# A change to a kernel

A Trainium2 kernel in raw Bass. Each change is traced through the code before it is run; then its result is given, and at the end why.

## The inputs

From the reference program:

~~~python
D_MODEL = 1024
BATCH = 1
SEQ = 512
DEPTH = 1
DEC_BATCH = 1
DEC_SEQ = 32
PAST_LEN = 1024
CHUNK = 64
D_MIX = D_MODEL
D_MLSTM = D_MIX // 2
D_RET = D_MIX - D_MLSTM
H_M = 4
H_R = 4
DH_M = D_MLSTM // H_M
DH_R = D_RET // H_R
D_FF = ((8 * D_MODEL // 3 + 255) // 256) * 256
D_IN = 4 * D_MLSTM + 4 * D_RET + 2 * H_M
ROPE_BASE = 10000.0
EPS = 1e-6
GN_EPS = 1e-5
LOG_GAMMA = np.log(1.0 - 2.0 ** (-5.0 - np.arange(H_R))).astype(np.float32)
kernel_name = "hymba_mlstm_retention_macaron_stream_step"
_drawn_inputs = setup_inputs
def setup_inputs(seed: int = 0) -> dict:
    key = jax.random.key(seed)
    ks = jax.random.split(key, 24)
    nrm = jax.random.normal
    gain = lambda k, d: 1.0 + 0.02 * nrm(k, (DEPTH, d), jnp.float32)
    b_gates = jnp.concatenate([
        0.1 * nrm(ks[10], (DEPTH, H_M), jnp.float32),
        jnp.linspace(3.0, 6.0, H_M, dtype=jnp.float32)[None, :] + 0.1 * nrm(ks[11], (DEPTH, H_M), jnp.float32)], axis=-1)
    return {
        "x_prompt": nrm(ks[0], (BATCH, SEQ, D_MODEL), jnp.float32),
        "x_sample": nrm(ks[1], (DEC_BATCH, DEC_SEQ, D_MODEL), jnp.float32),
        "state_mlstm_C": 0.1 * nrm(ks[2], (DEPTH, DEC_BATCH, H_M, DH_M, DH_M), jnp.float32),
        "state_mlstm_n": 0.1 * nrm(ks[3], (DEPTH, DEC_BATCH, H_M, DH_M), jnp.float32),
        "state_mlstm_m": 0.5 * nrm(ks[4], (DEPTH, DEC_BATCH, H_M), jnp.float32),
        "state_ret_R": 0.1 * nrm(ks[5], (DEPTH, DEC_BATCH, H_R, DH_R, DH_R), jnp.float32),
        "g_ffn1": gain(ks[6], D_MODEL),
        "w_ffn1_gate": nrm(ks[7], (DEPTH, D_MODEL, D_FF), jnp.float32) * D_MODEL ** -0.5,
        "w_ffn1_up": nrm(ks[8], (DEPTH, D_MODEL, D_FF), jnp.float32) * D_MODEL ** -0.5,
        "w_ffn1_down": nrm(ks[9], (DEPTH, D_FF, D_MODEL), jnp.float32) * D_FF ** -0.5,
        "g_mix": gain(ks[12], D_MODEL),
        "w_in": nrm(ks[13], (DEPTH, D_MODEL, D_IN), jnp.float32) * D_MODEL ** -0.5,
        "b_gates": b_gates,
        "g_gn_mlstm": gain(ks[14], D_MLSTM),
        "g_gn_ret": gain(ks[15], D_RET),
        "w_out": nrm(ks[16], (DEPTH, D_MIX, D_MODEL), jnp.float32) * D_MIX ** -0.5,
        "g_ffn2": gain(ks[17], D_MODEL),
        "w_ffn2_gate": nrm(ks[18], (DEPTH, D_MODEL, D_FF), jnp.float32) * D_MODEL ** -0.5,
        "w_ffn2_up": nrm(ks[19], (DEPTH, D_MODEL, D_FF), jnp.float32) * D_MODEL ** -0.5,
        "w_ffn2_down": nrm(ks[20], (DEPTH, D_FF, D_MODEL), jnp.float32) * D_FF ** -0.5,
        "g_final": 1.0 + 0.02 * nrm(ks[21], (D_MODEL,), jnp.float32),
    }
def setup_inputs(seed=0):
    import zlib
    import numpy as np
    out = dict(_drawn_inputs(seed))
    spreads = {}
    factors = {'g_ffn1': 3.336, 'g_gn_mlstm': 8.0, 'g_gn_ret': 7.545, 'g_ffn2': 8.0, 'g_final': 2.743}
    for name, (base, spread) in spreads.items():
        noise = np.random.default_rng([zlib.crc32(name.encode()), seed]).standard_normal(out[name].shape)
        drawn = base * np.exp(spread * noise) if base else spread * noise
        out[name] = __import__('jax').numpy.asarray(drawn.astype(out[name].dtype))
    for name, factor in factors.items():
        out[name] = (out[name] * factor).astype(out[name].dtype)
    return out
~~~

## The kernel

This version passes the check below. Parts that the changes do not touch are left out, as marked.

~~~python
from contextlib import ExitStack
import numpy as np
import concourse.bass as bass
from concourse import mybir
ALU = mybir.AluOpType
ACT = mybir.ActivationFunctionType
F32 = mybir.dt.float32
F32R = mybir.dt.float32r
P = 128
H = 4
EPS = 1e-6
GN_EPS = 1e-5
# ... lines 13 to 15 left out
def shape_tables(tp, ts):
# ... lines 17 to 32 left out
    assert table.shape == (P, 2 * t + 8 * P + 8)
    return table
def hybrid_trunk_step(nc, x_prompt, x_sample, state_mlstm_C, state_mlstm_n, state_mlstm_m, state_ret_R,
# ... lines 36 to 39 left out
    TP, D = x_prompt.shape[1], x_prompt.shape[2]
    TS = x_sample.shape[1]
    T = TP + TS
    TH = T // 2
    DT = D // P
    F = w_ffn1_gate.shape[2]
    FT = F // P
    NC = TP // P
    CH = [slice(c * P, (c + 1) * P) for c in range(NC)] + [slice(TP, T)]
    V1 = P + 1
    assert D == 8 * P and T % 2 == 0 and TH <= 512 and TP == 512 and TS == 32
    STD = 4
    PAIRS = (range(0, 8), range(8, 18))
    FC, F0 = (12, FT - 12), (0, 12)
    DOWN_K = [[(0, 6), (6, 12)], [(0, 5), (5, FT - 12)]]
    UNITS_F, TILES_F = 2 * STD + 4 * DT, 2 * STD + 2 * DT
    U_F1 = 0
    U_GATE = U_F1 + UNITS_F
    U_IN = U_GATE + 1
    U_OUT = U_IN + 8 * H
    U_F2 = U_OUT + DT
    U_END = U_F2 + UNITS_F
# ... lines 62 to 67 stand in the diff
    LAST_COLS = [slice(2 * P, T), slice(0, 2 * P)]
    END_CHUNKS = [(2, 3, NC), (0,), (1,)]
    END_COLS = [slice(2 * P, T), slice(0, P), slice(P, 2 * P)]
    STEP_OF = {c: step for step, chunks in enumerate(END_CHUNKS) for c in chunks}
    DVE_COLS, ACT_COLS = slice(0, 5 * P), slice(5 * P, D)
    RAW = 4
    T_F1 = 0
    T_GATE = T_F1 + TILES_F
    T_IN = T_GATE + 1
    T_OUT = T_IN + 8 * H
    T_F2 = T_OUT + DT
    T_STD = (T_F1, T_F2)
    T_DOWN = [[t + 2 * STD + DT * c for c in range(2)] for t in T_STD]
    def down_unit(s):
        for n in range(2):
            for c in range(2):
                if U_DOWN[n][c] <= s < U_DOWN[n][c] + 2 * DT:
                    return n, c, s - U_DOWN[n][c]
# ... lines 86 to 105 left out
    with ExitStack() as ctx:
        at = {"next": -(-nc.sbuf_base // 32) * 32}
        def sb(name, shape, dt=F32):
            handle = nc.alloc_sbuf_tensor_at(name, shape, dt, offset=at["next"])
            at["next"] += -(-int(np.prod(shape[1:])) * 4 // 32) * 32
            return handle
        def sem(name):
            return ctx.enter_context(nc.semaphore(name))
        xT = sb("xT", [P, DT, T])
# ... lines 115 to 120 left out
        sq_sum, ident = sum_ident[:, 0:T], sum_ident[:, T:T + P]
# ... lines 122 to 125 left out
        w_gates = sb("w_gates", [P, DT, 2 * H])
        row_small = sb("row_small", [H, 16])
        G_FFN1, G_MIX, G_FFN2, G_FINAL, G_GN = (DT * n for n in range(5))
        xg_region = at["next"]
        xg_hi = sb("xg_hi", [P, DT, T], F32R)
        xg_lo = sb("xg_lo", [P, DT, T], F32R)
        xg_end = at["next"]
        at["next"] = xg_region
        y_tok = sb("y_tok", [P, NC + 1, D])
        x_gain = sb("x_gain", [P, 2, T])
        rms_tok = sb("rms_tok", [P, 2, NC + 1])
        rms_bias = sb("rms_bias", [P, NC + 1])
        assert at["next"] <= xg_end
        at["next"] = stage_region = xg_end
        x_tok = sb("x_tok", [P, NC + 1, D])
        gain_rows = sb("gain_rows", [5 * DT, P])
        x_squared = sb("x_squared", [P, D])
# ... lines 143 to 148 stand in the diff
        h_lo = sb("h_lo", [P, FC[0], T], F32R)
        gate_n = sq
        h_f = sb("h_f", [P, T])
        x_op_hi = sb("x_op_hi", [P, 3, KH, TH], F32R)
        x_op_lo = sb("x_op_lo", [P, 3, KH, TH], F32R)
        w_src = sb("w_src", [P, BLOCKS - 1, KH, P])
        kept_region = at["next"]
        kept = sb("kept", [P, 2, 4, TH])
        pair_gate = sq, rstd
        pair_h = h_f, sq_sum
        ffn_end = at["next"]
        at["next"] = kept_region + 4 * TH * 4
        gate_s = sb("gate_s", [P, T])
        gate_r = sb("gate_r", [P, T])
        assert at["next"] <= ffn_end
        at["next"] = xg_region
        x_late_hi = sb("x_late_hi", [P, 4, KH, TH], F32R)
        x_late_lo = sb("x_late_lo", [P, 4, KH, TH], F32R)
        assert at["next"] <= xg_end
        at["next"] = h_region + STD * T * 4
        x_hat = sb("x_hat", [P, DT, T])
        assert at["next"] <= h_region + FC[0] * T * 4
        at["next"] = h_region + (FC[0] + STD) * T * 4
        x_sum = sb("x_sum", [P, 4, KH, TH])
        assert at["next"] <= h_region + 2 * FC[0] * T * 4
# ... lines 174 to 184 left out
        assert at["next"] <= y_ret_end
# ... lines 186 to 212 left out
        assert at["next"] <= after_y_f
# ... lines 214 to 223 left out
        assert at["next"] <= nc.sbuf_usable_end, (at["next"], nc.sbuf_usable_end, ffn_end, mixer_end)
# ... lines 225 to 231 left out
        dense = [ctx.enter_context(nc.psum_tensor(f"dense{n}", [P, 2, 512], F32)) for n in range(2)]
        X = ctx.enter_context(nc.psum_tensor("core_banks", [P, 4, 512], F32))
# ... lines 234 to 246 left out
        def last_turn(c):
            return X[0:TS, 3, 0:P] if c == NC else X[:, 3, CH[c]] if c == 1 else X[:, 2, CH[c]]
# ... lines 249 to 280 left out
        x_loaded = [sem(f"x_loaded{c}") for c in range(NC + 1)]
        x_end_loaded = sem("x_end_loaded")
        gains_loaded = sem("gains_loaded")
        quarter_loaded = [[sem(f"quarter_loaded{n}_{q}") for q in range(2)] for n in range(2)]
        quarter_hi = [sem(f"quarter_hi{n}") for n in range(2)]
        quarter_lo = [sem(f"quarter_lo{n}") for n in range(2)]
        ones_ready = sem("ones_ready")
        consts_ready = sem("consts_ready")
        gains_ready = sem("gains_ready")
        gains_moved = sem("gains_moved")
        w_loaded = [sem(f"w_loaded{n}") for n in range(RAW)]
        gates_loaded = sem("gates_loaded")
        gate_slots_zeroed = sem("gate_slots_zeroed")
        w_hi_ready = sem("w_hi_ready")
        w_lo_ready = sem("w_lo_ready")
        unit_done = sem("unit_done")
        x_moved = sem("x_moved")
        x_taken = sem("x_taken")
        x_taken_act = sem("x_taken_act")
# ... lines 300 to 305 stand in the diff
        xg_hi_ready = sem("xg_hi_ready")
        xg_lo_ready = sem("xg_lo_ready")
        norm_sums = sem("norm_sums")
        norm_root = sem("norm_root")
        rstd_ready = sem("rstd_ready")
        silu_ready = sem("silu_ready")
        silu_scaled = sem("silu_scaled")
        h_hi_ready = sem("h_hi_ready")
        h_lo_ready = sem("h_lo_ready")
        table_loaded = sem("table_loaded")
        mixer_consts = sem("mixer_consts")
        state_loaded = sem("state_loaded")
        bm_hi_ready = sem("bm_hi_ready")
        bm_split_ready = sem("bm_split_ready")
        gates_biased = sem("gates_biased")
        gates_ln = sem("gates_ln")
        gate_rows_ready = sem("gate_rows_ready")
        gate_cols_moved = sem("gate_cols_moved")
# ... lines 324 to 380 left out
        pool_step = sem("pool_step")
        def chained(eng, s):
            count = [0]
            def link(ins):
                count[0] += 1
                ins.then_inc(s, 1)
                eng.wait_ge(s, count[0])
            return link
        def w_rows(w):
            return w[0].rearrange("(k p) n -> p k n", p=P)
        block = ctx.enter_context(nc.Block())
        @block.sync
        def _(sp):
            def load_x(c):
                if c == NC - 1:
                    sp.dma_start(x_tok[:, c, 0:D // 2], x_prompt[0, CH[c], 0:D // 2]).then_inc(x_loaded[c], 16)
                    sp.dma_start(x_tok[:, c, D // 2:D], x_prompt[0, CH[c], D // 2:D]).then_inc(x_end_loaded, 16)
# ... lines 398 to 404 stand in the diff
            load_x(2)
            def load_quarter(u, q):
                k = slice(q * DT // 4, (q + 1) * DT // 4)
                sp.dma_start(w_raw[:, u, k, :], w_rows((w_ffn1_gate, w_ffn1_up)[u])[:, k, 0:P]).then_inc(quarter_loaded[u][q], 16)
            load_quarter(0, 0)
            load_x(3)
            load_quarter(1, 0)
            load_quarter(0, 1)
            load_quarter(1, 1)
            sp.dma_start(w_raw[:, 0, DT // 2:DT, :], w_rows(w_ffn1_gate)[:, DT // 2:DT, 0:P]).then_inc(w_loaded[0], 16)
            sp.dma_start(w_raw[:, 1, DT // 2:DT, :], w_rows(w_ffn1_up)[:, DT // 2:DT, 0:P]).then_inc(w_loaded[1], 16)
            sp.dma_start(row_small[:, 0:1], b_gates[0, 0:H].rearrange("(h a) -> h a", a=1)).then_inc(gates_loaded, 16)
            sp.dma_start(row_small[:, 1:2], b_gates[0, H:2 * H].rearrange("(h a) -> h a", a=1)).then_inc(gates_loaded, 16)
            sp.dma_start(row_small[:, 2:3], state_mlstm_m[0, 0].rearrange("(h a) -> h a", a=1)).then_inc(gates_loaded, 16)
            def load(i, s, step, source, nk):
                if s >= RAW:
                    sp.wait_ge(w_lo_ready, s - RAW + 1 + step * i)
                sp.dma_start(w_raw[:, s % RAW, 0:nk, :], source).then_inc(w_loaded[s % RAW], 16)
            def load_pair(n, p, w):
# ... lines 424 to 427 left out
                for o, view in blocks:
                    if p - 2 in PAIRS[p >= PAIRS[1][0]]:
                        sp.wait_ge(block_lo, BLOCKS * (P_ - 2) + o + 1)
                    elif e == 0:
                        if p == 0:
                            sp.wait_ge(unit_done, U_STD[n] + 1)
                        else:
                            sp.wait_ge(block_lo, BLOCKS * (P_ - 2) + o + 1)
                    else:
                        sp.wait_ge(w_lo_ready, units_before(n, 0 if p == 1 else 1))
                    sp.dma_start(source(e, o), view).then_inc(block_loaded[e][o], 16)
            def load_down(n, c, u, w):
# ... lines 440 to 442 left out
                if u < RAW:
                    P_ = pair_index(n, PAIRS[c][-1])
                    sp.wait_ge(block_lo, BLOCKS * P_ + (2, BLOCKS, 6, 6)[s % RAW])
                load(0, s, 0, w[:, F0[c] + a:F0[c] + b, j * P:(j + 1) * P], b - a)
            def ffn(n, w_gate, w_up, w_down):
                gate_v, up_v, down_v = w_rows(w_gate), w_rows(w_up), w_rows(w_down)
                for u in range(0 if n else 2, 2 * STD):
                    load(0, U_STD[n] + u, 0, (gate_v, up_v)[u % 2][:, :, (u // 2) * P:(u // 2 + 1) * P], DT)
                    if n == 0 and u == 3:
                        sp.dma_start(w_gates[:, :, :], w_rows(w_in)[:, :, 8 * H * P:8 * H * P + 2 * H]).then_inc(gates_loaded, 16)
# ... lines 453 to 462 left out
            for h in range(2 * H):
# ... lines 464 to 466 left out
                if h == 0:
                    sp.wait_ge(unit_done, U_GATE)
                    sp.dma_start(table[:, :], tables[:, :]).then_inc(table_loaded, 16)
                    sp.dma_start(state_in[:, 0:H, 0:P], state_mlstm_C[0, 0].rearrange("h d e -> d h e")).then_inc(state_loaded, 16)
                    sp.dma_start(state_in[:, H:2 * H, 0:P], state_ret_R[0, 0].rearrange("h d e -> d h e")).then_inc(state_loaded, 16)
                    for hh in range(H):
                        sp.dma_start(state_in[:, hh, P:V1], state_mlstm_n[0, 0, hh].rearrange("(d a) -> d a", a=1)).then_inc(state_loaded, 16)
# ... lines 474 to 476 left out
            sp.wait_ge(states_ready, 2 * H)
            stores = 0
            for state, C_out, n_out, R_out in ((state_p, C_prompt, n_prompt, R_prompt), (state_s, C_sample, n_sample, R_sample)):
                sp.dma_start(C_out[0, 0].rearrange("h d e -> d h e"), state[:, 0:H, 0:P]).then_inc(stored, 16)
                sp.dma_start(R_out[0, 0].rearrange("h d e -> d h e"), state[:, H:2 * H, 0:P]).then_inc(stored, 16)
                for hh in range(H):
                    sp.dma_start(n_out[0, 0, hh].rearrange("(d a) -> d a", a=1), state[:, hh, P:V1]).then_inc(stored, 16)
                stores += 2 + H
            for out_m, t in ((m_prompt, M_OUT), (m_sample, M_OUT + 1)):
                sp.dma_start(out_m[0, 0].rearrange("(h a) -> h a", a=1), row_small[:, t:t + 1]).then_inc(stored, 16)
                stores += 1
            sp.wait_ge(stored, 16 * stores)
            ffn(1, w_ffn2_gate, w_ffn2_up, w_ffn2_down)
            for c in (2, 3, NC, 0, 1):
                sp.wait_ge(y_done[c], 1 if c >= 2 else 2)
                if c < NC:
                    sp.dma_start(y_prompt[0, CH[c], :], y_tok[:, c, :]).then_inc(stored, 16)
                else:
                    sp.dma_start(y_sample[0, :, :], y_tok[0:TS, c, :]).then_inc(stored, 16)
            sp.wait_ge(stored, 16 * (stores + NC + 1))
        @block.tensor
        def _(pe):
# ... lines 499 to 524 left out
            def tile_free(t, i=0, step=0):
                if t < 2:
                    pe.wait_ge(x_taken, len(X_BY_DVE) - 2 * (1 - t))
# ... lines 528 to 530 left out
            def norm_sums_of(n):
                if n:
                    pe.wait_ge(sq_added, DT * n)
                else:
                    pe.wait_ge(x_rstd_ready, 1)
                    out = whole(X[:, 0:2, :])
                    for c in range(NC + 1):
                        n_c = P if c < NC else TS
                        last = nc.tensor.transpose(out[:, CH[c]], x_rstd[0:n_c, c:c + 1].broadcast_to([n_c, P]), ident[0:n_c, 0:n_c])
# ... lines 540 to 658 left out
            def turn_out(i, j):
# ... lines 660 to 663 left out
                for c in range(NC):
                    nc.tensor.transpose(X[:, b, CH[c]], x_gain[:, j % 2, CH[c]], ident[:, :])
                nc.tensor.transpose(X[0:TS, b + 1, 0:P], x_gain[:, j % 2, TP:T], ident[:, :]).then_inc(out_turned, 1)
# ... lines 667 to 688 left out
            def column_sums(out, source, chunks):
                for c in chunks:
                    n = P if c < NC else TS
                    last = nc.tensor.matmul(out[0:n, c:c + 1], source[:, CH[c]], ones[:, 0:1], start=True, stop=True)
                return last
            def turn_last(step):
# ... lines 695 to 697 left out
                for c in END_CHUNKS[step]:
                    last = nc.tensor.transpose(last_turn(c), x_gain[:, j % 2, CH[c]], ident[:, :])
# ... lines 700 to 702 left out
                    pe.wait_ge(last_summed, 1)
                else:
                    pe.wait_ge(rms_bias_ready, 1)
                    pe.wait_ge(sq_ready, DT * 3 + step)
                if step == 2:
                    pe.wait_ge(final_root, 1)
                column_sums(final_sum(step)[:, SUM_AT[step]:SUM_AT[step] + NC + 1], sq, END_CHUNKS[step]).then_inc(final_sums, 1)
            def turn_dummies(n):
                for _ in range(n):
                    nc.tensor.transpose(X[:, 1, 0:P], ident[:, :], ident[:, :])
            pe.wait_ge(ones_ready, 1)
            for _ in range(WARM_UP):
                nc.tensor.matmul(X[:, 1, 0:P], ones[:, :], ones[:, :], start=True, stop=True)
            pe.wait_ge(consts_ready, 2)
            for c, half in X_PIECES:
                if (c, half) == (2, 0):
                    pe.wait_ge(gains_loaded, 16 * 6)
# ... lines 720 to 728 stand in the diff
                    for k in range(DT // 2):
                        j = half * DT // 2 + k
# ... lines 731 to 736 stand in the diff
                return projected(h, what)[:, cols]
            def step_scores(h):
                if h >= H:
                    pe.wait_ge(rotated, 2 * (h - H) + 2)
                pe.wait_ge(evicted, T_IN + 4 * h + 3)
                if h:
                    pe.wait_ge(normed, h)
                    pe.wait_ge(normed_act, h)
                else:
                    pe.wait_ge(past_ready, 1)
                if h:
                    pe.wait_ge(y_ready, h)
                for c in range(NC):
                    nc.tensor.transpose(X[:, 0, CH[c]], p(h, 1, CH[c]), ident[:, :])
                for c in range(NC):
                    nc.tensor.transpose(X[:, 1, CH[c]], p(h, 2, CH[c]), ident[:, :])
                nc.tensor.transpose(X[:, 2, 0:P], sample_block(h, 1), ident[:, :])
                nc.tensor.transpose(X[:, 2, P:2 * P], sample_block(h, 2), ident[:, :])
                for c in range(NC):
                    nc.tensor.matmul(X[:, 3, CH[c]], p(h, 1, CH[c]), p(h, 0, CH[c]), start=True, stop=True)
                nc.tensor.matmul(X[:, 2, 2 * P:2 * P + TS], sample_block(h, 1), p(h, 0, CH[NC]),
# ... lines 758 to 780 left out
            def step_turn(h):
# ... lines 782 to 784 left out
                for c in range(NC):
                    nc.tensor.transpose(flat[:, CH[c]], o_tok[:, c, :], ident[:, :])
                nc.tensor.transpose(flat[:, TP:TP + P], o_tok[:, NC, :], ident[:, :]).then_inc(turned, 1)
# ... lines 788 to 794 left out
            def gate_columns():
                pe.wait_ge(gate_rows_ready, 1)
                for c in range(NC):
                    nc.tensor.transpose(X[:, 2, c * 64:(c + 1) * 64], row_cols[:, CH[c]], ident[0:64, 0:64])
                nc.tensor.transpose(X[0:TS, 2, NC * 64:(NC + 1) * 64], row_cols[:, TP:T], ident[0:64, 0:64])
# ... lines 800 to 857 left out
        def _(act):
            link = chained(act, act_step)
# ... lines 860 to 878 left out
            def square(j, norm):
                act.wait_ge(sq_added, DT * (norm - 1) + j)
                nc.scalar.activation(sq[:, :], xT[:, j, :], ACT.Square).then_inc(sq_ready, 1)
            def normed_hi(i, j, t, g, step):
# ... lines 883 to 885 left out
                nc.scalar.activation(xg_hi[:, j + step * i, :], xT[:, j + step * i, :], ACT.Copy,
                                     scale=gains[:, bass.ds(g + j + step * i, 1)]).then_inc(xg_hi_ready, 1)
            def root(n):
# ... lines 889 to 892 left out
                nc.scalar.activation(rstd[:, :].rearrange("p (a b) -> p a b", a=2), X[:, 0:2, 0:TH], ACT.Sqrt, scale=1.0 / D,
# ... lines 894 to 932 left out
            def copy_product(n, p, o):
                e, P_ = p % 2, pair_index(n, p)
                act.wait_ge(product_done, BLOCKS * P_ + o + 1)
                nc.scalar.activation(kept[:, e, KEPT.index(o), :], pair_banks(e)[BANK[o]], ACT.Copy).then_inc(product_copied, 1)
# ... lines 937 to 1005 left out
            def down(n, c):
                for j in range(DT):
# ... lines 1008 to 1023 left out
                    else:
# ... lines 1025 to 1028 left out
                        nc.scalar.activation(x_gain[:, j % 2, :], xT[:, j, :], ACT.Copy,
                                             scale=gains[:, G_FINAL + j:G_FINAL + j + 1]).then_inc(x_gained, 1)
            def last_times_gain(step):
# ... lines 1032 to 1034 left out
                nc.scalar.activation(x_gain[:, (DT - 1) % 2, cols], xT[:, DT - 1, cols], ACT.Copy,
                                     scale=gains[:, G_FINAL + DT - 1:G_FINAL + DT]).then_inc(x_gained, 1)
            def last_root(step):
                act.wait_ge(final_sums, step + 1)
                if step:
# ... lines 1040 to 1042 left out
                    last = nc.scalar.activation(rms_tok[:, 0, c:c + 1], final_sum(step)[:, a:a + 1], ACT.Sqrt, scale=1.0 / D,
                                                bias=rms_bias[:, c:c + 1])
                else:
                    nc.scalar.activation(rms_tok[:, 0, 2:4], final_sum(0)[:, 2:4], ACT.Sqrt, scale=1.0 / D, bias=eps[:, :])
                    last = nc.scalar.activation(rms_tok[0:TS, 0, NC:NC + 1], final_sum(0)[0:TS, NC:NC + 1], ACT.Sqrt, scale=1.0 / D,
# ... lines 1048 to 1054 left out
            def last_part():
                last_times_gain(0)
                last_root(0)
                scale_chunk(3, slice(0, D))
                act.wait_ge(early_sums, 1)
                nc.scalar.activation(rms_bias[:, 0:2], final_sum(1)[:, EARLY_SUM:EARLY_SUM + 2], ACT.Identity, scale=1.0 / D, bias=eps[:, :])\
                    .then_inc(rms_bias_ready, 1)
                last_times_gain(1)
                last_root(1)
                last_times_gain(2)
                last_root(2)
                scale_chunk(0, ACT_COLS)
                scale_chunk(1, ACT_COLS)
            for n, g in enumerate((g_ffn1, g_mix, g_ffn2)):
                nc.scalar.dma_start(gain_rows[n * DT:(n + 1) * DT, :], g[0].rearrange("(k p) -> k p", p=P)).then_inc(gains_loaded, 16)
            nc.scalar.dma_start(gain_rows[G_FINAL:G_FINAL + DT, :], g_final.rearrange("(k p) -> k p", p=P)).then_inc(gains_loaded, 16)
            nc.scalar.dma_start(gain_rows[G_GN:G_GN + H, :], g_gn_mlstm[0].rearrange("(k p) -> k p", p=P)).then_inc(gains_loaded, 16)
            nc.scalar.dma_start(gain_rows[G_GN + H:G_GN + 2 * H, :], g_gn_ret[0].rearrange("(k p) -> k p", p=P)).then_inc(gains_loaded, 16)
            act.wait_ge(consts_ready, 2)
            link(nc.scalar.activation(unused[:, :], eps[:, :], ACT.Square))
            def square_x(n, c):
                act.wait_ge(x_loaded[c], 16)
                if c == NC - 1:
# ... lines 1078 to 1085 stand in the diff
            act.wait_ge(gains_moved, 1)
            nc.scalar.activation(gains[:, :], X[:, 3, 0:5 * DT], ACT.Copy).then_inc(gains_ready, 1)
            act.wait_ge(x_moved, X_PIECES.index(X_BY_ACT) + 1)
            c, half = X_BY_ACT
            a = half * DT // 2
            nc.scalar.activation(xT[:, a:a + DT // 2, CH[c]], dense[c % 2][:, half, :].rearrange("p (k d) -> p k d", d=P), ACT.Copy)\
                .then_inc(x_taken_act, 1)
            def quarter_to_hi(u, q):
                k = slice(q * DT // 4, (q + 1) * DT // 4)
                act.wait_ge(quarter_loaded[u][q], 16)
                nc.scalar.activation(w_hi[:, u, k, :], w_raw[:, u, k, :], ACT.Copy).then_inc(quarter_hi[u], 1)
            quarter_to_hi(0, 0)
            for j in range(DT):
                act.wait_ge(x_taken, len(X_BY_DVE) - (j < DT // 2))
                if j == DT // 2:
                    act.wait_ge(x_taken_act, 1)
                normed_hi(0, j, None, G_FFN1, 0)
                if j == 0:
# ... lines 1104 to 1111 left out
            for n, c in enumerate(X_ORDER[-2:]):
                square_x(len(X_ORDER) - 2 + n, c)
# ... lines 1114 to 1145 left out
            def step_weights(h):
# ... lines 1147 to 1149 left out
                for c in range(NC + 1):
                    n = P if c < NC else TS
                    last = nc.scalar.activation(weights[0:n, CH[c]], weights_arg[0:n, CH[c]], ACT.Exp,
# ... lines 1153 to 1157 left out
                for c in range(NC + 1):
                    if h:
                        source = row_all[:, h % 2, CH[c]]
                    else:
                        source = X[:, 2, CH[c]] if c < NC else X[:, 3, 0:TS]
                    last = nc.scalar.activation(past[:, CH[c]], source, ACT.Exp, bias=m_prev_all[:, h, c:c + 1])
# ... lines 1164 to 1167 left out
            link(nc.scalar.activation(unused[:, :], eps[:, :], ACT.Exp))
            act.wait_ge(gates_biased, 1)
            link(nc.scalar.activation(rows[:, E_ROW, :], rows[:, F_ROW, :], ACT.Abs))
            link(nc.scalar.activation(rows[:, LF_ROW, :], rows[:, E_ROW, :], ACT.Exp, scale=-1.0))
            nc.scalar.activation(rows[:, E_ROW, :], rows[:, LF_ROW, :], ACT.Ln, bias=ones[0:H, 0:1]).then_inc(gates_ln, 1)
            link(nc.scalar.activation(unused[:, :], eps[:, :], ACT.Exp))
# ... lines 1174 to 1215 left out
        def _(dve):
            link = chained(dve, dve_step)
# ... lines 1218 to 1230 left out
            def normed_lo(i, j, norm, g, step):
                dve.wait_ge(xg_hi_ready, DT * norm + j + 1 + step * i)
                nc.vector.scalar_tensor_tensor(
                    xg_lo[:, j + step * i, :], xT[:, j + step * i, :], gains[:, bass.ds(g + j + step * i, 1)],
# ... lines 1235 to 1261 left out
            def sum_t2(n, p):
# ... lines 1263 to 1267 left out
                nc.vector.tensor_tensor(source(e, 2), source(e, 1), source(e, 5), ALU.add).then_inc(pair_summed, 1)
            def sum_t4(n, p):
# ... lines 1270 to 1272 left out
                nc.vector.tensor_tensor(source(e, 6), source(e, 2), source(e, 3), ALU.add).then_inc(pair_summed, 1)
# ... lines 1274 to 1293 left out
            def make_x_hat(n, norm, j):
                g = (G_FFN1, None, G_FFN2)[norm] + j
                nc.vector.scalar_tensor_tensor(x_hat[:, j, :], xT[:, j, :], gains[:, g:g + 1], rstd[:, :], ALU.mult, ALU.mult)\
                    .then_inc(x_made, 1)
            def make_x_sum(n, k):
                x11, x12, x21, x22 = (x_source(0), x_source(3), x_hat[:, 0:KH, TH:T], x_source(6))
                a, b, op = ((x21, x22, ALU.subtract), (x11, x_source(1), ALU.add), (x11, x21, ALU.add),
# ... lines 1301 to 1303 left out
            def gate_first(n, p, Q):
# ... lines 1305 to 1309 left out
                nc.vector.tensor_tensor(pair_gate[0][:, 0:TH], pair_banks(0)[2], kept[:, 0, 0, :], ALU.add).then_inc(pair_gate_made, 1)
            def gate_second(n, p):
                dve.wait_ge(product_copied, 4 * pair_index(n, p) + 4)
                nc.vector.tensor_tensor(pair_gate[1][:, TH:T], kept[:, 0, 3, :], kept[:, 0, 1, :], ALU.add).then_inc(pair_gate_made, 1)
# ... lines 1314 to 1317 left out
            def up_first(n, p):
# ... lines 1319 to 1325 left out
                nc.vector.tensor_tensor(pair_h[0][:, 0:TH], pair_banks(1)[2], kept[:, 1, 0, :], ALU.add).then_inc(pair_up_taken, 1)
# ... lines 1327 to 1330 left out
            def up_second(n, p):
                dve.wait_ge(product_copied, 4 * pair_index(n, p) + 4)
                nc.vector.tensor_tensor(pair_h[1][:, TH:T], kept[:, 1, 3, :], kept[:, 1, 1, :], ALU.add)
# ... lines 1334 to 1456 left out
            def down(n, c, norm):
                for j in range(DT):
# ... lines 1459 to 1471 left out
                    if n and c and j == DT - 1:
# ... lines 1473 to 1475 left out
                        scale_last(2, slice(0, D))
                        scale_last(NC, slice(0, D))
# ... lines 1478 to 1490 left out
                    nc.vector.tensor_tensor(sq[:, :], xT[:, j, :], xT[:, j, :], ALU.mult).then_inc(sq_ready, 1)
                    if n == 0 and j == DT - 1:
                        dve.wait_ge(sq_ready, DT)
                        nc.vector.tensor_tensor(sq_sum[:, :], sq_sum[:, :], sq[:, :], ALU.add).then_inc(sq_added, 1)
# ... lines 1495 to 1498 left out
            def add_residual(s, unit_step, i, j, tile, factor, step):
                dve.wait_ge(unit_done, s + 1 + unit_step * i)
                x = split_cols(xT[:, j + step * i, :])
                nc.vector.scalar_tensor_tensor(x, halves(tile), factor, x, ALU.mult, ALU.add).then_inc(evicted, 1)
            def last_residual(step, tile):
# ... lines 1504 to 1506 left out
                nc.vector.scalar_tensor_tensor(xT[:, j, cols], tile[:, part, a:a + cols.stop - cols.start], 0.5, xT[:, j, cols],
                                               ALU.mult, ALU.add).then_inc(last_part_taken, 1)
                dve.wait_ge(last_part_taken, step + 1)
                dve.wait_ge(sq_added, DT * 3 - 1)
                nc.vector.tensor_tensor(sq[:, cols], xT[:, j, cols], xT[:, j, cols], ALU.mult).then_inc(sq_ready, 1)
                if step == 0:
                    dve.wait_ge(sq_ready, DT * 3)
                    nc.vector.tensor_tensor(sq[:, cols], sq[:, cols], sq_sum[:, cols], ALU.add).then_inc(last_summed, 1)
# ... lines 1515 to 1524 left out
                if NC in chunks:
                    last = nc.vector.tensor_copy(y_tok[0:TS, NC, j * P:(j + 1) * P], last_turn(NC))
                last.then_inc(out_taken, 1)
                dve.wait_ge(final_root, step + 1)
                last = nc.vector.reciprocal(rms_tok[:, 1, a:b], rms_tok[:, 0, a:b])
                if NC in chunks:
                    last = nc.vector.reciprocal(rms_tok[0:TS, 1, NC:NC + 1], rms_tok[0:TS, 0, NC:NC + 1])
                last.then_inc(final_rstd, 1)
            def scale_last(c, cols):
                n = P if c < NC else TS
                dve.wait_ge(final_rstd, STEP_OF[c] + 1)
                dve.wait_ge(out_taken, DT + STEP_OF[c])
                nc.vector.tensor_scalar(y_tok[0:n, c, cols], y_tok[0:n, c, cols], rms_tok[0:n, 1, c:c + 1], None, ALU.mult)\
                    .then_inc(y_done[c], 1)
            for c, half in X_BY_DVE:
                dve.wait_ge(x_moved, X_PIECES.index((c, half)) + 1)
                if c < NC:
                    tiles = dense[c % 2][:, half, :].rearrange("p (k d) -> p k d", d=P)
# ... lines 1543 to 1550 stand in the diff
                nc.vector.tensor_tensor(w_lo[:, u, k, :], w_raw[:, u, k, :], w_hi[:, u, k, :].bitcast(F32), ALU.subtract)\
                    .then_inc(quarter_lo[u], 1)
            quarter_to_lo(0, 0)
            for j in range(DT):
                normed_lo(0, j, 0, G_FFN1, 0)
                if j == 0:
                    quarter_to_lo(1, 0)
                if j == 1:
                    quarter_to_lo(0, 1)
                    quarter_to_lo(1, 1)
                if j == 3:
                    for u in range(2):
# ... lines 1563 to 1570 stand in the diff
                    return nc.vector.tensor_tensor(split_cols(out), halves(bank_of(t)), split_cols(rstd[:, :]), ALU.mult)
                return nc.vector.scalar_tensor_tensor(split_cols(out), halves(bank_of(t)), scale, split_cols(rstd[:, :]),
                                                      ALU.mult, ALU.mult)
            def take_rotated(t, n):
                if n:
                    dve.wait_ge(rotated, n)
                else:
                    dve.wait_ge(tables_scaled, 1)
                tile = halves(bank_of(t))
                nc.vector.tensor_tensor(split_cols(rot[:, 0, :]), tile, split_cols(table[:, COS:COS + T]), ALU.mult)
                for a, b in ((0, 64), (64, 0)):
                    last = nc.vector.tensor_tensor(split_cols(rot[a:a + 64, 1, :]), tile[b:b + 64],
                                                   split_cols(table[b:b + 64, SIN:SIN + T]), ALU.mult)
                last.then_inc(evicted, 1)
            def gate_rows_start():
                dve.wait_ge(unit_done, U_GATE + 1)
                tile = halves(bank_of(T_GATE))
                nc.vector.tensor_tensor(split_cols(rows[:, I_ROW, :]), tile[0:H], split_cols(rstd[0:H, :]), ALU.mult)
# ... lines 1589 to 1594 left out
                nc.vector.scalar_tensor_tensor(rows[:, I_ROW, :], rows[:, I_ROW, :], row_small[:, 0:1], rows[:, E_ROW, :],
                                               ALU.add, ALU.add)
                nc.vector.scalar_tensor_tensor(rows[:, F_ROW, :], rows[:, F_ROW, :], row_small[:, 1:2], rows[:, LF_ROW, :],
                                               ALU.add, ALU.add).then_inc(gates_biased, 1)
                nc.vector.tensor_scalar(row_small[:, M_PREV:M_PREV + 1], row_small[:, 2:3], 0.0, None, ALU.mult)
                nc.vector.tensor_copy(row_small[:, M_PREV + NC:M_PREV + NC + 1], row_small[:, 2:3])
            def gate_rows_end():
                dve.wait_ge(gates_ln, 1)
                r = lambda n, cols=slice(0, T): rows[:, n, cols]
                link(nc.vector.scalar_tensor_tensor(r(LF_ROW), r(F_ROW), 0.0, r(E_ROW), ALU.min, ALU.subtract))
                nc.vector.tensor_tensor_scan(r(M_ROW, slice(0, TP)), r(LF_ROW, slice(0, TP)), r(I_ROW, slice(0, TP)), 0.0,
                                             ALU.add, ALU.max)
                nc.vector.tensor_tensor_scan(r(M_ROW, CH[NC]), r(LF_ROW, CH[NC]), r(I_ROW, CH[NC]), row_small[:, 2:3],
                                             ALU.add, ALU.max)
                for c in range(NC + 1):
                    n = P if c < NC else TS
                    last = nc.vector.tensor_tensor_scan(r(B_ROW, CH[c]), ones[0:H, 0:n], r(LF_ROW, CH[c]), 0.0, ALU.mult, ALU.add)
                link(last)
# ... lines 1613 to 1640 left out
            def step_states(h):
# ... lines 1642 to 1644 left out
                add = lambda c: X[:, 0 if c < 3 else 1, (c % 3) * V1:(c % 3 + 1) * V1]
                def kept(c, n):
                    if h < H:
                        return past[:, CH[c].stop - 1:CH[c].stop]
                    return float(np.exp(LOG_GAMMA[h - H] * np.float32(n)))
                sample_in = state_in[:, h, :]
                nc.vector.scalar_tensor_tensor(state_s[:, h, :], sample_in, kept(NC, TS), X[:, 1, V1:2 * V1], ALU.mult, ALU.add)
                link(nc.vector.tensor_copy(chain[:, 0, :], add(0)))
                for c in range(1, NC):
                    out = chain[:, c, :] if c < NC - 1 else state_p[:, h, :]
                    last = nc.vector.scalar_tensor_tensor(out, chain[:, c - 1, :], kept(c, P), add(c), ALU.mult, ALU.add)
                    if c < NC - 1:
                        link(last)
                last.then_inc(states_ready, 1)
            def step_norm(h):
# ... lines 1660 to 1670 left out
                link(last)
# ... lines 1672 to 1677 left out
                link(last)
                if h < H:
                    link(nc.vector.reciprocal(inv, den))
                    link(nc.vector.tensor_tensor(var, mean_var[:, :, 1], inv, ALU.mult))
                    link(nc.vector.tensor_tensor(var, var, inv, ALU.mult))
                    nc.vector.tensor_scalar(var, var, GN_EPS, None, ALU.add).then_inc(var_ready, 1)
                    dve.wait_ge(root_ready, h + 1)
                    link(nc.vector.tensor_tensor(scale, root, inv, ALU.mult))
                else:
                    nc.vector.tensor_scalar(var, mean_var[:, :, 1], GN_EPS, None, ALU.add).then_inc(var_ready, 1)
                    dve.wait_ge(root_ready, h + 1)
                    link(nc.vector.tensor_copy(scale, root))
                nc.vector.scalar_tensor_tensor(shift, mean_var[:, :, 0], -1.0, scale, ALU.mult, ALU.mult).then_inc(shift_ready, 1)
                dve.wait_ge(shift_ready, h + 1)
                for c in range(ACT_CHUNKS[0]):
                    last = nc.vector.tensor_scalar(o_tok[:, c, :], mixed(c), scale[:, c:c + 1], shift[:, c:c + 1],
                                                   ALU.mult, ALU.add)
# ... lines 1695 to 1703 left out
            def step_arg(h):
# ... lines 1705 to 1712 left out
                nc.vector.tensor_tensor(grid(weights_arg[:, 0:TP]), grid(row), m, ALU.add)
                nc.vector.tensor_tensor(weights_arg[0:TS, TP:T], row_end, mask[0:TS, 0:TS], ALU.add).then_inc(arg_ready, 1)
# ... lines 1715 to 1751 left out
            dve.wait_ge(y_hi_ready, 2 * H)
            nc.vector.tensor_tensor(y_lo(2 * H - 1), y_f[:, :], y_hi(2 * H - 1).bitcast(F32), ALU.subtract).then_inc(y_lo_ready, 1)
            split_lo(0, U_OUT + 3, 0)
            for j in range(3):
                add_residual(U_OUT + j, 0, 0, j, out_tile(j), 1.0, 0)
            for j in range(DT):
                if j > 1:
                    split_lo(0, U_OUT + j + 2, 0)
                if j > 2:
                    add_residual(U_OUT + j, 0, 0, j, out_tile(j), 1.0, 0)
                normed_lo(0, j, 2, G_FFN2, 0)
            ffn(1, 2)
        @block.gpsimd
        def _(pool):
            link = chained(pool, pool_step)
            def triangle(ap, pattern, op, fill, base=0, mult=1):
                return nc.gpsimd.affine_select(out=ap, in_=ap, compare_op=op, fill=fill, base=base, pattern=pattern,
# ... lines 1769 to 1777 stand in the diff
                    link(nc.gpsimd.memset(sq_sum[:, :], 0.0))
                pool.wait_ge(sq_ready, DT * (norm - 1) + j + 1 + step * i)
                if not reset:
                    pool.wait_ge(sq_added, DT * (norm - 1) + j + step * i)
                nc.gpsimd.tensor_tensor(sq_sum[:, :], sq_sum[:, :], sq[:, :], ALU.add).then_inc(sq_added, 1)
            def add_blocks(n, p, w):
                e, P_ = p % 2, pair_index(n, p)
                a = pair_tile(p) * P
                quarter = lambda k, m: w_rows(w)[:, KH * k:KH * (k + 1), a + m * P:a + (m + 1) * P]
                pool.wait_ge(block_loaded[e][1], 16 * (P_ // 2 + 1))
                nc.gpsimd.dma_start(source(e, 1), quarter(0, 0), accum_op=ALU.add).then_inc(block_summed[e][1], 16)
                pool.wait_ge(block_loaded[e][4], 16 * (P_ // 2 + 1))
                nc.gpsimd.dma_start(source(e, 4), quarter(1, 1), accum_op=ALU.add).then_inc(block_summed[e][4], 16)
            def ffn(n, norm, w_gate, w_up):
                for p in range(NP):
                    add_blocks(n, p, (w_gate, w_up)[p % 2])
                pool.wait_ge(pair_h_lo, NP * (n + 1))
                for j in range(DT - 1):
                    add_square(0, j, norm + 1, 0, reset=j == 0)
                    if n == 0 and j == DT - 2:
                        pool.wait_ge(unit_done, U_GATE - 3)
# ... lines 1799 to 1805 stand in the diff
            link(nc.gpsimd.memset(mask[:, :], 0.0))
            link(triangle(mask[:, :], [[1, P]], ALU.is_ge, -1e30, mult=-1))
            link(nc.gpsimd.memset(sel[:, :, :], 1.0))
            link(triangle(sel[:, :, :], [[-1, H], [0, P]], ALU.is_equal, 0.0))
            nc.gpsimd.memset(row_cols[:, :], 0.0)
            nc.gpsimd.memset(scores[:, TP:T], 0.0)
            nc.gpsimd.memset(k_tail[:, NC, :], 0.0)
            nc.gpsimd.memset(v_tok[:, NC, 0:P], 0.0)
            nc.gpsimd.memset(o_tok[:, NC, :], 0.0)
            nc.gpsimd.memset(neg_m_exp[:, :, :], 1.0)
            nc.gpsimd.memset(v_tok[:, :, P:V1], 1.0)
            nc.gpsimd.memset(small[:, 0, :], 1.0)
            nc.gpsimd.memset(mean_var[:, :, :], 0.0)
            nc.gpsimd.memset(small[:, 6, :], -0.5)
            nc.gpsimd.memset(state_in[:, H:2 * H, P:V1], 0.0).then_inc(mixer_consts, 1)
            def step_q_past(h):
                if h < H:
                    pool.wait_ge(past_ready, h + 1)
# ... lines 1824 to 1853 left out
            for h in range(2 * H):
                for u in range(4):
                    if h == 1 and u == 3:
                        spread_row(3)
                    if h >= H and u < 2:
                        pool.wait_ge(evicted, T_IN + 4 * h + u + 1)
                        nc.gpsimd.tensor_tensor(projected(h, u), rot[:, 0, :], rot[:, 1, :], ALU.add).then_inc(rotated, 1)
# ... lines 1861 to 1876 left out
_INS = ['x_prompt', 'x_sample', 'state_mlstm_C', 'state_mlstm_n', 'state_mlstm_m', 'state_ret_R', 'g_ffn1',
        'w_ffn1_gate', 'w_ffn1_up', 'w_ffn1_down', 'g_mix', 'w_in', 'b_gates', 'g_gn_mlstm', 'g_gn_ret', 'w_out',
        'g_ffn2', 'w_ffn2_gate', 'w_ffn2_up', 'w_ffn2_down', 'g_final']
def kernel(**inputs):
# ... lines 1881 to 1884 left out
    xp, xs = inputs['x_prompt'].shape, inputs['x_sample'].shape
# ... lines 1886 to 1899 left out
~~~

## The check

Each version is built for the chip and then run in the instruction-level simulator with its race detector on. The run must end, and the outputs must be finite and agree with the reference within bounds. A version can fail by a data race, a semaphore race, a deadlock, NaN or inf, wrong values, a read of memory that it has not written, or a refusal by the build. The simulator fills memory that was never written with NaN and refuses most reads of bytes that still belong to an earlier tile.

## Change 1, to the kernel above

~~~diff
--- before.py
+++ after.py
@@ -62,6 +62,10 @@
     U_STD = (U_F1, U_F2)
     U_DOWN = [[u + 2 * STD + 2 * DT * c for c in range(2)] for u in U_STD]
     X_ORDER = (0, 1, NC, 2, 3)
+    SAMPLE_PARTS = P // TS
+    SAMPLE_COLS = D // SAMPLE_PARTS
+    SAMPLE_TURNS = SAMPLE_COLS // P
+    assert TS * SAMPLE_PARTS == P and SAMPLE_TURNS * P * SAMPLE_PARTS == D
     X_PIECES = [(c, half) for c in X_ORDER for half in ((0, 1) if c < NC else (0,))]
     X_BY_ACT = (2, 1)
     X_BY_DVE = [piece for piece in X_PIECES if piece != X_BY_ACT]
@@ -143,6 +147,7 @@
         x_sums = sb("x_sums", [P, NC + 1])
         x_rstd = sb("x_rstd", [P, NC + 1])
         minus_half = sb("minus_half", [P, NC + 1])
+        sample_pick = sb("sample_pick", [P, TS])
         at["next"] = stage_region
         h_region = at["next"]
         h_hi = sb("h_hi", [P, FC[0], T], F32R)
@@ -300,6 +305,8 @@
         x_summed = sem("x_summed")
         x_mean_ready = sem("x_mean_ready")
         x_rstd_ready = sem("x_rstd_ready")
+        sample_summed = sem("sample_summed")
+        picks_ready = sem("picks_ready")
         evicted = sem("evicted")
         sq_ready = sem("sq_ready")
         sq_added = sem("sq_added")
@@ -398,7 +405,8 @@
                 elif c < NC:
                     sp.dma_start(x_tok[:, c, :], x_prompt[0, CH[c], :]).then_inc(x_loaded[c], 16)
                 else:
-                    sp.dma_start(x_tok[0:TS, c, :], x_sample[0, :, :]).then_inc(x_loaded[c], 16)
+                    sp.dma_start(x_tok[:, c, 0:SAMPLE_COLS], x_sample[0].rearrange("t (q d) -> (t q) d", q=SAMPLE_PARTS))\
+                        .then_inc(x_loaded[c], 16)
             load_x(0)
             load_x(1)
             load_x(NC)
@@ -720,9 +728,8 @@
                     nc.tensor.transpose(X[:, 3, 0:5 * DT], gain_rows[:, :], ident[0:5 * DT, 0:5 * DT]).then_inc(gains_moved, 1)
                 pe.wait_ge(x_end_loaded if (c, half) == (NC - 1, 1) else x_loaded[c], 16)
                 if c == NC:
-                    for j in range(DT):
-                        last = nc.tensor.transpose(X[:, 2, j * TS:(j + 1) * TS], x_tok[0:TS, c, j * P:(j + 1) * P],
-                                                   ident[0:TS, 0:TS])
+                    for j in range(SAMPLE_TURNS):
+                        last = nc.tensor.transpose(X[:, 2, j * P:(j + 1) * P], x_tok[:, c, j * P:(j + 1) * P], ident[:, :])
                 else:
                     if c >= 2:
                         pe.wait_ge(x_taken, X_BY_DVE.index((c - 2, half)) + 1)
@@ -731,6 +738,10 @@
                         last = nc.tensor.transpose(dense[c % 2][:, half, k * P:(k + 1) * P], x_tok[:, c, j * P:(j + 1) * P],
                                                    ident[:, :])
                 last.then_inc(x_moved, 1)
+            pe.wait_ge(picks_ready, 1)
+            pe.wait_ge(x_summed, X_ORDER.index(NC) + 1)
+            nc.tensor.matmul(X[0:TS, 0, 0:1], sample_pick[:, :], x_sums[:, NC:NC + 1], start=True, stop=True)\
+                .then_inc(sample_summed, 1)
             turn_dummies(KEEP_WARM)
             ffn(0, 0)
             def p(h, what, cols):
@@ -1078,8 +1089,8 @@
                     act.wait_ge(x_end_loaded, 16)
                 if n:
                     act.wait_ge(x_summed, n)
-                r = P if c < NC else TS
-                nc.scalar.activation(x_squared[0:r, :], x_tok[0:r, c, :], ACT.Square, accum_out=x_sums[0:r, c:c + 1])\
+                n_cols = D if c < NC else SAMPLE_COLS
+                nc.scalar.activation(x_squared[:, 0:n_cols], x_tok[:, c, 0:n_cols], ACT.Square, accum_out=x_sums[:, c:c + 1])\
                     .then_inc(x_summed, 1)
             for n, c in enumerate(X_ORDER[:-2]):
                 square_x(n, c)
@@ -1543,8 +1554,9 @@
                     a = half * DT // 2
                     nc.vector.tensor_copy(xT[:, a:a + DT // 2, CH[c]], tiles).then_inc(x_taken, 1)
                 else:
-                    tiles = X[:, 2, 0:DT * TS].rearrange("p (k d) -> p k d", d=TS)
-                    nc.vector.tensor_copy(xT[:, :, CH[c]], tiles).then_inc(x_taken, 1)
+                    tiles = X[:, 2, 0:SAMPLE_COLS].rearrange("p (j t q) -> p j q t", t=TS, q=SAMPLE_PARTS)
+                    nc.vector.tensor_copy(xT[:, :, CH[c]].rearrange("p (q j) t -> p j q t", j=SAMPLE_TURNS), tiles)\
+                        .then_inc(x_taken, 1)
             def quarter_to_lo(u, q):
                 k = slice(q * DT // 4, (q + 1) * DT // 4)
                 dve.wait_ge(quarter_hi[u], q + 1)
@@ -1563,8 +1575,11 @@
                         dve.wait_ge(w_hi_ready, u + 1)
                         nc.vector.tensor_tensor(w_lo[:, u, DT // 2:DT, :], w_raw[:, u, DT // 2:DT, :],
                                                 w_hi[:, u, DT // 2:DT, :].bitcast(F32), ALU.subtract).then_inc(w_lo_ready, 1)
+            dve.wait_ge(sample_summed, 1)
+            nc.vector.tensor_scalar(x_rstd[0:TS, NC:NC + 1], X[0:TS, 0, 0:1], 1.0 / D, EPS, ALU.mult, ALU.add)\
+                .then_inc(x_mean_ready, 1)
             dve.wait_ge(x_summed, NC + 1)
-            nc.vector.tensor_scalar(x_rstd[:, :], x_sums[:, :], 1.0 / D, EPS, ALU.mult, ALU.add).then_inc(x_mean_ready, 1)
+            nc.vector.tensor_scalar(x_rstd[:, 0:NC], x_sums[:, 0:NC], 1.0 / D, EPS, ALU.mult, ALU.add).then_inc(x_mean_ready, 1)
             ffn(0, 0)
             def take(t, out, scale=None):
                 if scale is None:
@@ -1769,9 +1784,12 @@
                                                channel_multiplier=mult)
             nc.gpsimd.memset(ones[:, :], 1.0).then_inc(ones_ready, 1)
             link(nc.gpsimd.memset(ident[:, :], 0.0))
-            link(nc.gpsimd.memset(x_sums[:, :], 0.0))
+            link(nc.gpsimd.memset(x_rstd[:, :], 1.0))
             triangle(ident[:, :], [[-1, P]], ALU.not_equal, 1.0).then_inc(consts_ready, 1)
             nc.gpsimd.memset(eps[:, :], EPS).then_inc(consts_ready, 1)
+            link(nc.gpsimd.memset(sample_pick[:, :], 1.0))
+            link(triangle(sample_pick[:, :], [[-SAMPLE_PARTS, TS]], ALU.is_ge, 0.0))
+            triangle(sample_pick[:, :], [[SAMPLE_PARTS, TS]], ALU.is_ge, 0.0, base=SAMPLE_PARTS - 1, mult=-1).then_inc(picks_ready, 1)
             def add_square(i, j, norm, step, reset=False):
                 if reset:
                     pool.wait_ge(norm_sums, norm)
@@ -1799,7 +1817,7 @@
                         nc.gpsimd.memset(w_hi[:, U_GATE % 4, :, :].bitcast(F32), 0.0).then_inc(gate_slots_zeroed, 1)
             link(nc.gpsimd.memset(sq_sum[:, :], 0.0))
             link(nc.gpsimd.memset(minus_half[:, :], -0.5))
-            pool.wait_ge(x_mean_ready, 1)
+            pool.wait_ge(x_mean_ready, 2)
             nc.gpsimd.tensor_tensor(x_rstd[:, :], x_rstd[:, :], minus_half[:, :], ALU.pow).then_inc(x_rstd_ready, 1)
             ffn(0, 0, w_ffn1_gate, w_ffn1_up)
             pool.wait_ge(unit_done, U_GATE)
~~~

### Trace

1. Hunks in order.
   - Constants: SAMPLE_PARTS = 128/32 = 4, SAMPLE_COLS = 1024/4 = 256, SAMPLE_TURNS = 2.
   - New buffer `sample_pick` [128, 32], 128 bytes per partition, after `minus_half` in the stage region.
   - Semaphores `sample_summed` and `picks_ready`.
   - SP: the sample load fills 128 partitions by 256 columns of `x_tok[:, NC]`.
   - PE: two 128×128 transposes into X bank 2, then a matmul into `X[0:TS, 0, 0:1]`.
   - ACT: the sample square covers all partitions and 256 columns.
   - DVE: a new unscrambling copy, and the mean split in two with two `x_mean_ready` increments.
   - Pool: the `x_sums` memset becomes an `x_rstd` memset, the pick matrix is built, and the wait becomes `x_mean_ready` 2.

2. DMA layout. `x_sample[0].rearrange("t (q d) -> (t q) d", q=4)` has t stride 1024 and q stride 256, so (t q) is one dim of stride 256 and count 128. Partition 4t+q holds x[t, 256q : 256q+256]. The destination is [128, 256]; shapes match and partitions come from dim 0.

3. Transposes. For j = 0 and 1, `X[p, 2, 128j + 4t + q]` = x_tok[4t+q, 128j+p] = x[t, 256q + 128j + p]. The last column is 255, inside the 512 of bank 2, and the old form also used 256 columns. `ident[:, :]` is 128×128, matching the 128 input partitions.

4. DVE copy. Source "(j t q) -> p j q t" with t=32, q=4 gives j=2, with steps 128, 1 and 4. The destination "p (q j) t -> p j q t" with j=2 makes the middle index k = 2q+j. Feature 256q+128j+p is 128(2q+j)+p, which is xT[p, 2q+j, TP+t]. Trials: j=0,q=0 gives k=0; j=1,q=1 gives 3, feature 384; j=1,q=3 gives 7, feature 896. All are right. Each side has a partition dim and three free dims, within the four `step_elem`/`num_elem` pairs of the Trainium skill's SBUF page. One fp32 PSUM input going to SBUF is legal on VectorE.

5. Pick matrix. The first select has mult 1, pattern -4t, is_ge: it keeps 1 where p-4t >= 0. The second has base 3, mult -1, pattern +4t: it keeps where p <= 4t+3. For t=0 the ones are p 0..3; for t=31 they are 124..127. The memset and first select are both linked; the second increments `picks_ready`. The extra links only raise the local count and the waits that go with it.

6. Row sums. ACT writes `x_sums[:, NC:NC+1]` for all 128 partitions, each the sum of 256 squares. The matmul is pick.T @ column, 32 outputs of four partials each: the full token sum. Operands are fp32 [128,32] and [128,1]; `column_sums` uses the same one-column form. Output is one word in bank 0 on 32 partitions, with start set.

7. Could the removed `x_sums` memset leave NaN? Columns 0..3 are written for 128 rows by `accum_out`, and column NC is now too. The DVE reads only `x_sums[:, 0:NC]`; PE reads column NC. Does `accum_out` add onto old bytes? The Trainium skill says the results are summed in the engine's own accumulator, which is then an output, not a sum taken into SBUF. Each column has one writing instruction, so nothing stale is needed.

8. x_rstd coverage. The Pool power reads all 128×5. Rows 32..127 of column NC hold 1.0 from the memset. That memset is linked before the ident select whose increment feeds `consts_ready`, which PE waits at 2 before `sample_summed`; DVE's first write is therefore after it. The two DVE writes are disjoint. Pool reads after both: one engine makes both increments, and a value of 2 requires both. `norm_sums_of(0)` reads only `x_rstd[0:32, 4:5]` for the sample, as before.

9. Is the PE wait on x_summed sound? X_ORDER.index(4)+1 = 3. ACT runs chunks 0, 1, NC as n = 0, 1, 2, each waiting for x_summed n, so 3 means NC is finished. Later squares write columns 2 and 3, different words from column 4, while PE reads column 4.

10. Deadlock question: PE now waits ahead of `ffn(0, 0)`. The three early squares need only x_loaded and consts_ready and stand before ACT's `gains_moved` wait. `picks_ready` depends only on Pool's own start-up. DVE's `sample_summed` wait follows its w_lo work, whose inputs come from SP and ACT; PE's piece loop needs `x_taken`, which DVE gives earlier in its stream. Pool then waits for 2, both from DVE, whose second one needs x_summed 5 as before. The last two squares follow ACT's hi splits, for which x_taken and x_taken_act suffice. No cycle appears.

11. Bank 0. `WARM_UP` and `turn_dummies` write bank 1; gains use bank 3; the sample turn uses bank 2; prompt chunks use `dense`. So no other engine is in bank 0 when the matmul writes, and DVE reads it after `sample_summed`. The next printed PE write to bank 0 is `norm_sums_of(0)`, which waits for x_rstd_ready, hence x_mean_ready 2, hence that DVE read finishing. Could a standard FFN tile reach bank 0 earlier? `bank_of` is left out. `tile_free` for t < 2 waits on x_taken, which guards `dense`, and `step_scores` fills X banks 0 to 3 around projections, pointing at a ring of `dense` only for those projections.

12. Overlay of `sample_pick`. Stage offsets: x_tok 20480, gain_rows 512, x_squared 4096, three 32-byte columns, so it sits at 25184 to 25312. `h_hi` is 12×2176 = 26112 bytes, so this lies in slot 11, and in x_hat slot 7. x_hat is written by DVE using rstd, long after DVE itself has waited on `sample_summed`; h_hi slot 11 comes later still. The PE read and Pool writes are thus both before. Space does not grow past h_hi, so no total changes.

13. Old tenants. x_tok columns 256..1023 of chunk NC are unwritten, and the printed readers are the two transposes and the square, all limited to 256. `x_squared[:, 0:256]` is rewritten by ACT after waiting x_summed 2. The square's `r` had no other printed use. Two more semaphores are taken; the total is not countable from the printed lines.

14. Weighing: the riskiest new access is the bank 0 word read by DVE before PE reuses the bank; `pool.wait_ge(x_mean_ready, 2)` feeding x_rstd_ready closes it. Layout, picks and coverage all work out by number. What remains is the unseen tile ring and the semaphore count. The forecast is a pass.

Verdict before the run: it passes the check (chance of passing: 88 in 100).

### Result

The version passed the check. It also gave the right result on a Trainium2 chip.

## Why change 1 passed

A near version failed with a data race:

~~~text
PsumBankConflict: PSUM bank conflict (core 0): PE WRITE(core_banks) and the earlier Activation READ(core_banks) both use PSUM bank 7, partitions 0-31, and nothing orders them: the earlier instruction is Activation instruction #11 and engine PE is only synchronized with Activation instructions through #10.
Prior Instruction I-9925 : ACT Activation wait:S[gains_moved]>=1 out=[dt.float32@gains_57_set:[[40, 128], [1, 40]]] in=[dt.float32@core_banks_set+1536:[[2048, 128], [1, 40]], 0, 1, 0] func=ActivationFunctionType.Copy  update:S[gains_ready]++1
[cut]
~~~

From that version to this one:

~~~diff
--- before.py
+++ after.py
@@ -741,5 +741,5 @@
             pe.wait_ge(picks_ready, 1)
             pe.wait_ge(x_summed, X_ORDER.index(NC) + 1)
-            nc.tensor.matmul(X[0:TS, 3, 5 * DT:5 * DT + 1], sample_pick[:, :], x_sums[:, NC:NC + 1], start=True, stop=True)\
+            nc.tensor.matmul(X[0:TS, 0, 0:1], sample_pick[:, :], x_sums[:, NC:NC + 1], start=True, stop=True)\
                 .then_inc(sample_summed, 1)
             turn_dummies(KEEP_WARM)
@@ -1577,5 +1577,5 @@
                                                 w_hi[:, u, DT // 2:DT, :].bitcast(F32), ALU.subtract).then_inc(w_lo_ready, 1)
             dve.wait_ge(sample_summed, 1)
-            nc.vector.tensor_scalar(x_rstd[0:TS, NC:NC + 1], X[0:TS, 3, 5 * DT:5 * DT + 1], 1.0 / D, EPS, ALU.mult, ALU.add)\
+            nc.vector.tensor_scalar(x_rstd[0:TS, NC:NC + 1], X[0:TS, 0, 0:1], 1.0 / D, EPS, ALU.mult, ALU.add)\
                 .then_inc(x_mean_ready, 1)
             dve.wait_ge(x_summed, NC + 1)
~~~

The easiest place to break was the PSUM bank of the new matmul. PE issues it after `pe.wait_ge(x_summed, X_ORDER.index(NC) + 1)`, which is 3, so it knows that ACT has finished three squares. ACT's next work is `act.wait_ge(gains_moved, 1)` and the copy that reads `X[:, 3, 0:5 * DT]`. PE waits for nothing that this copy signals before the matmul.

The near version wrote `X[0:TS, 3, 5 * DT:5 * DT + 1]`, column 40, just past the 40 columns that the copy reads. The words are disjoint, the bank is not. The message names that pair: a PE write and Activation instruction #11, whose wait is `gains_moved` and whose input has 40 columns, both in bank 7, partitions 0-31, with PE synchronized only through #10. `dense` holds four banks, so bank 7 is `X` bank 3.

The passing line writes `X[0:TS, 0, 0:1]`. ACT has no printed read of `X` bank 0 in that window. DVE reads the word after `sample_summed`, and `pool.wait_ge(x_mean_ready, 2)` puts that read before `x_rstd_ready`, on which `norm_sums_of(0)` waits.

The deciding rule, that engines are kept apart by bank and quadrant and not by address, is in the message and in the Trainium skill's PSUM page.

The trace in hindsight. The forecast was right, and step 11 decided it: it put gains in bank 3 and the matmul in bank 0, though it never noted that ACT's gains read is unordered with the matmul.

Step 10 is false twice. "need only x_loaded and consts_ready": `square_x` also waits for x_summed 1 and 2 at n = 1 and 2. "x_taken and x_taken_act suffice": the last two squares also stand behind `gains_moved`, `x_moved` and `quarter_loaded`, and chunk 3 waits for `x_end_loaded`. None closes a cycle in the printed lines.

Step 11's "ring of `dense` only" was a guess, as `bank_of` is left out; step 12's h_hi timing also rests on left-out lines. The pass settles in the build and the simulator the bank reuse, overlay and semaphore-count doubts, and the chip result was right too.

To carry over. When a change adds a small PSUM result in free columns of a used bank, list every other engine's access to that bank and quadrant and check that a semaphore orders each one with the new write; disjoint columns do not help.
